# A change to a kernel

A Trainium2 kernel in raw Bass for eight cores. Each change is traced through the code before it is run; then its result is given, and at the end why.

## The inputs

From the reference program:

~~~python
D_MODEL = 1024
BATCH = 1
SEQ = 1024
DEPTH = 1
CHUNK = 64
N_MEM = 256
RMS_EPS = 1e-6
NEG_INF = -1e30
D_FF = 2816
ML_HEADS = 4
ML_DV = D_MODEL // 8
ML_DQK = ML_DV // 2
ML_V_W = ML_HEADS * ML_DV
ML_QK_W = ML_HEADS * ML_DQK
CONV_W = 4
SW_QHEADS = 8
SW_KVHEADS = 2
SW_DH = 64
SW_Q_W = SW_QHEADS * SW_DH
SW_KV_W = SW_KVHEADS * SW_DH
WINDOW = 128
WIN_CHUNKS = WINDOW // CHUNK
ROPE_THETA = 500000.0
ROT_DIM = SW_DH // 4
MX_HEADS = 4
MX_DH = 128
MX_W = MX_HEADS * MX_DH
N_BRANCH = 3
IN_SIZES = (ML_QK_W, ML_QK_W, ML_V_W, ML_HEADS, ML_HEADS, ML_V_W,
            SW_Q_W, SW_KV_W, SW_KV_W, MX_W, N_BRANCH * D_MODEL)
IN_TOTAL = int(sum(IN_SIZES))
IN_SPLITS = [int(s) for s in np.cumsum(IN_SIZES)[:-1]]
kernel_name = "hybrid_mlstm_swa_memattn_macaron"
~~~

The reference program's inputs, by name, type and shape, before any split over the cores:

~~~text
x: float32 [1, 1024, 1024]
mem: float32 [1, 256, 1024]
positions: int32 [1, 1024]
ffn1_norm: float32 [1, 1024]
ffn1_w_in: float32 [1, 1024, 5632]
ffn1_w_out: float32 [1, 2816, 1024]
mix_norm: float32 [1, 1024]
mem_norm: float32 [1, 1024]
w_in: float32 [1, 1024, 5896]
b_gate: float32 [1, 3072]
ml_conv_q: float32 [1, 4, 256]
ml_conv_k: float32 [1, 4, 256]
ml_b_i: float32 [1, 4]
ml_b_f: float32 [1, 4]
ml_out_norm: float32 [1, 512]
sw_q_norm: float32 [1, 64]
sw_k_norm: float32 [1, 64]
sw_sinks: float32 [1, 8]
mx_w_kv: float32 [1, 1024, 1024]
mx_q_norm: float32 [1, 128]
mx_k_norm: float32 [1, 128]
w_br_ml: float32 [1, 512, 1024]
w_br_sw: float32 [1, 512, 1024]
w_br_mx: float32 [1, 512, 1024]
w_out: float32 [1, 1024, 1024]
ffn2_norm: float32 [1, 1024]
ffn2_w_in: float32 [1, 1024, 5632]
ffn2_w_out: float32 [1, 2816, 1024]
~~~

## The kernel

This version passes the check below. Parts that the changes do not touch are left out, as marked.

~~~python
import math
from contextlib import ExitStack
import numpy as np
import concourse.bass as bass
from concourse import mybir
F32 = mybir.dt.float32
F32R = mybir.dt.float32r
I32 = mybir.dt.int32
ALU = mybir.AluOpType
ACT = mybir.ActivationFunctionType
AX = mybir.AxisListType
CORES = 8
P = 128
D = 1024
KD = D // P
# ... lines 16 to 29 left out
MLH = 4
# ... lines 31 to 59 left out
STATE_BANK = (0, 2, 3, 4)
LAST_ROWS = 2 * NPRE
COLS = {}
for _n, _w in (("ffn1", KD), ("mix", KD), ("ffn2", KD), ("mem", KD), ("convq", 8),
               ("convk", 8), ("mlnorm", 4), ("swq", 1), ("swk", 1), ("mxq", 1), ("mxk", 1),
               ("sink", SWH), ("bi", 1), ("bf", 1), ("inv", 1), ("eps", 1), ("id", P)):
    COLS[_n] = (sum(w for _, w in COLS.values()), _w)
NCOL = sum(w for _, w in COLS.values())
# ... lines 68 to 128 left out
UNIT = {_u: _j for _j, _u in enumerate(UNITS)}
# ... lines 130 to 138 left out
OUT_BANK = {P1: 4, P5: 0, P2: 4, P4: 0, P7: 4, P6: 0, P3: 4}
# ... lines 140 to 198 left out
def build(nc, xT, xrows, memT, pos, ceil_d, neg_d, wts, cols_d, const_d, sel_d, bg_d, out):
    with ExitStack() as top:
# ... lines 201 to 241 left out
        third, fourth = ([sb(f"{n}_{part}", [P, 1024], F32R)[:, :] for part in ("hi", "lo")] for n in ("third", "fourth"))
# ... lines 243 to 311 left out
        state_lo = sb_over("state_lo", [P, KD, 2 * P], F32R)
# ... lines 313 to 342 left out
        state_hi = sb_over("state_hi", [P, KD, 2 * P], F32R)
# ... lines 344 to 392 left out
        c_st = kw_flat[:, 0:MLH * 2 * P].rearrange("p (h e) -> p h e", h=MLH)
# ... lines 394 to 414 left out
        bank = [pair[i // 2][:, (i % 2) * HT:(i % 2 + 1) * HT] for i in range(8)]
# ... lines 416 to 444 left out
        state_full, state_rounded, state_split, cst_ready, vs_ready = (
            sem(n) for n in ("state_full", "state_rounded", "state_split", "cst_ready", "vs_ready"))
        cq_squared, sk_squared, sq_scaled, sq_squared, sv_copied = (
            sem(n) for n in ("cq_squared", "sk_squared", "sq_scaled", "sq_squared", "sv_copied"))
# ... lines 449 to 465 left out
        mq_silu, mo_done, em_copied, e_exp, den_abs, d2_ready, t_root = ((ml_by_act, i) for i in range(1, 8))
# ... lines 467 to 498 left out
        def split_lo(eng, n):
            eng.wait_ge(hi_by[hi_engine(n)], HI_COUNT[n])
            hi, lo = split_slot(n)
            done = lo_by[lo_engine(n)]
            if n != B_K:
                eng.tensor_tensor(lo[:, :], raw_of(n)[:, :], hi[:, :], ALU.subtract).then_inc(done, 1)
            else:
                wide_hi, wide_raw = (w.rearrange("p (k n) -> p k n", k=KD) for w in (hi[:, :], raw_of(n)[:, :]))
# ... lines 507 to 723 left out
        def _(pe):
            def passes(dst, w_hi, w_lo, m_hi, m_lo, first, last):
                pe.matmul(dst, w_hi, m_hi, start=first, stop=False)
                pe.matmul(dst, w_hi, m_lo, start=False, stop=False)
                return pe.matmul(dst, w_lo, m_hi, start=False, stop=last)
            def weight(n, c):
                hi, lo = split_slot(n)
                return hi[:, c * P:(c + 1) * P], lo[:, c * P:(c + 1) * P]
            def row_weight(n, c):
                hi, lo = split_slot(n)
                return hi[:, half(c)], lo[:, half(c)]
            def feature_group(dst, n, hi, lo, tokens, before=None):
                for k in range(KD):
                    if before and k == 0:
                        before()
                    mm = passes(dst, *weight(n, k), hi[:, k, tokens], lo[:, k, tokens], k == 0, k == KD - 1)
# ... lines 740 to 758 left out
            def part_of_product(tile, i, k):
                hi, lo = unit_slot(UNIT["in", tile, i])
                w = slice(k * P, (k + 1) * P)
                dst = bank[product_bank(tile, i)]
                pe.matmul(dst, hi[:, w], hs_hi[:, i, k, :], start=k == 0 and i not in CHAINED, stop=False, skip_group_check=True)
                pe.matmul(dst, hi[:, w], hs_lo[:, i, k, :], start=False, stop=False, skip_group_check=True)
                return pe.matmul(dst, lo[:, w], hs_hi[:, i, k, :], start=False, stop=k == 3, skip_group_check=True)
# ... lines 766 to 805 left out
            def gates_group(dst, t):
                w = split_slot(B_K)[0]
                for k in range(KD):
                    pe.wait_ge(h_ready, 8 * t + k + 1)
                    pe.matmul(dst, w[:, k * P:(k + 1) * P], h_hi[:, k, half(t)], start=k == 0, stop=False)
                    mm = pe.matmul(dst, w[:, k * P:(k + 1) * P], h_lo[:, k, half(t)], start=False, stop=k == KD - 1)
                return mm
            def product_out(p, i):
                j = UNIT["out", p, i]
                hi, lo = unit_slot(j)
                pe.wait_ge(unit_ready, j + 1)
                pe.wait_ge(u_ready, U_READY[p, i])
                for d in range(4):
# ... lines 819 to 827 left out
                    dst = bank[OUT_BANK[i] + d]
                    pe.matmul(dst, hi[:, w], us_hi[:, i, :], start=i not in OUT_CHAINED, stop=False, skip_group_check=True)
                    pe.matmul(dst, hi[:, w], us_lo[:, i, :], start=False, stop=False, skip_group_check=True)
                    mm = pe.matmul(dst, lo[:, w], us_hi[:, i, :], start=False, stop=True, skip_group_check=True)
                    if d % 2:
                        mm.then_inc(product_signal(p, i, d // 2)[0], 1)
            def project_plain(p, order):
                early = 4 if p else 0
                def tile_of(o, c):
# ... lines 837 to 839 left out
                    hi, lo = unit_slot(j)
# ... lines 841 to 845 left out
                    return passes(bank[4 + o % 4], hi[:, w], lo[:, w], us_hi[:, i, :], us_lo[:, i, :], c == 0, c == 1)
# ... lines 847 to 933 left out
                mm.then_inc(block_done, 1)
                if b == 1:
                    pe.wait_ge(c_squared, 1)
                    for t in range(2):
                        mm = pe.matmul(bank[t], ones, c_sq[:, half(t)], start=True, stop=True)
                    mm.then_inc(c_sum, 1)
                turn_tokens(3 + b)
            def turn_rows():
                pe.wait_ge(rows_exp, 1)
                pe.wait_ge(rs_ready, 2)
                pe.wait_ge(ht_copied, LAST_ROWS - 1)
                for c in range(NT):
                    pe.transpose(bank[5][:, c * MLH:(c + 1) * MLH], cw[:, c * P:(c + 1) * P], ident[0:4, 0:4])
                    mm = pe.transpose(bank[5][:, NT * MLH + c:NT * MLH + c + 1], rs2[0:1, c // 4, c % 4 * P:(c % 4 + 1) * P], ident[0:1, 0:1])
                mm.then_inc(cw_turned, 1)
            def own_group(into, first, n, first_token, tokens):
                pe.wait_ge(*loaded(n))
                dst = bank[into][:, first:first + tokens]
                at = first_token - (T - WIN)
                for k in range(KD):
                    mm = pe.matmul(dst, raw_of(n)[:, k * P:(k + 1) * P], h_own[:, k, at:at + tokens], start=k == 0, stop=k == KD - 1)
                mm.then_inc(block_done, 1)
            def turn_keys(first, end):
                for t in range(first, end):
                    for f in range(2):
                        c = (t - first) * 2 + f
                        mm = pe.transpose(wide[3][:, c * P:(c + 1) * P], ml_k[:, f, t * P:(t + 1) * P], ident)
                mm.then_inc(kt_turned, 1)
            def turned_state(j):
                for k in (2 * j, 2 * j + 1):
                    dst = bank[STATE_BANK[j]][:, k % 2 * 2 * P:(k % 2 + 1) * 2 * P]
                    for t in range(NPRE):
                        tokens = slice(t * P, (t + 1) * P)
                        mm = passes(dst, h_hi[:, k, tokens], h_lo[:, k, tokens], kw_hi[:, t, :], kw_lo[:, t, :], t == 0, t == NPRE - 1)
                mm.then_inc(state_full, 1)
            pe.wait_ge(h_own_ready, 1)
            pe.wait_ge(c_rms, 1)
            for f in range(4):
                own_group(0, f * P, B_CQ + f, OWN, P)
            own_group(1, 0, B_SK, T - WIN, WIN)
            turn_rows()
            pe.wait_ge(cv_ready, 1)
            for f in range(4):
                own_group(2, f * P, B_SQ + f, OWN, P)
            pe.wait_ge(k_silu, 2)
            pe.wait_ge(ht_copied, LAST_ROWS)
            turn_keys(0, 4)
            n = B_SV
            pe.wait_ge(*loaded(n))
            for w in range(2):
                for k in range(KD):
                    mm = pe.matmul(bank[3][:, w * P:(w + 1) * P], h_own[:, k, 64 * w:64 * w + P], raw_of(n)[:, k * P:(k + 1) * P],
                                   start=k == 0, stop=k == KD - 1)
            mm.then_inc(block_done, 1)
            for f in range(2):
                own_group(4, f * CONVW, B_MQ + f, CONV0, CONVW)
            pe.wait_ge(kw_ready, 1)
            turn_keys(4, NPRE)
            pe.wait_ge(cwt_ready, 1)
            for f in range(4):
                own_group(5, f * P, B_MO + f, OWN, P)
            pe.wait_ge(kw_split, 2)
            pe.wait_ge(cq_squared, 1)
            turned_state(0)
            for f in range(4):
                pe.matmul(bank[6][:, f:f + 1], cq_sq[:, f * P:(f + 1) * P], ones[:, 0:1], start=True, stop=True)
            pe.wait_ge(sq_squared, 1)
            for f in range(4):
                mm = pe.matmul(bank[6][:, 4 + 2 * f:6 + 2 * f], sq_sq[:, f * P:(f + 1) * P], blk2, start=True, stop=True)
            mm.then_inc(stats_done, 1)
            pe.wait_ge(sk_squared, 1)
            pe.matmul(bank[1][:, 256:256 + WIN], blk64, k_sq, start=True, stop=True).then_inc(k_sum, 1)
            turned_state(1)
            pe.wait_ge(sv_copied, 1)
            turned_state(2)
            pe.wait_ge(mq_conv, 2)
            turned_state(3)
            pe.wait_ge(k_rms, 1)
            for f in range(2):
                for t in range(NPRE):
                    pe.matmul(bank[1][:, 2 * P + WIN + f:2 * P + WIN + f + 1], kw[:, t, f * P:(f + 1) * P], rms_t[:, t:t + 1],
                              start=t == 0, stop=t == NPRE - 1)
            pe.wait_ge(own_scaled, 1)
# ... lines 1017 to 1023 stand in the diff
                    passes(bank[2], o_hi[:, k, :], o_lo[:, k, :], hi, lo, k == 0, k == KD - 1)
                for c in range(2):
                    k = 2 * b + c
# ... lines 1027 to 1036 stand in the diff
            pe.matmul(bank[6][:, 256:256 + WIN], perm, k_win[:, :], start=True, stop=True).then_inc(k_swap, 1)
            def gate_group(g):
                dst = bank[g % 2]
                if g >= 2:
                    pe.wait_ge(gate_done, g - 1)
                else:
                    pe.wait_ge((state_split, cst_ready)[g], 1)
                if g == 0:
                    pe.wait_ge(own_scaled, 2)
                for part in (bg_hi, bg_lo):
                    pe.matmul(dst, sel_r[:, g * P:(g + 1) * P], part, start=part is bg_hi, stop=False)
                for b in range(4):
                    n = B_GATE + 4 * g + b
                    pe.wait_ge(*(split_signal(n) if is_split(n) else loaded(n)))
                    for c in range(2):
                        k = 2 * b + c
                        if is_split(n):
                            mm = passes(dst, o_hi[:, k, :], o_lo[:, k, :], *row_weight(n, c), False, False)
                        else:
                            mm = pe.matmul(dst, own[:, k, :], raw_of(n)[:, half(c)], start=False, stop=c == 1)
                    mm.then_inc(block_done, 1)
            gate_group(0)
            pe.wait_ge(mq_conv, 2)
            pe.wait_ge(*mo_done)
            pe.wait_ge(ck_ready, 1)
            for h in range(MXH):
# ... lines 1063 to 1069 stand in the diff
                pe.wait_ge(*mx_prob)
                for h in range(first, end):
                    for c in range(2):
                        mm = pe.transpose(wide[2][:, (2 * h + c) * P:(2 * h + c + 1) * P], p_mx[:, h, c * P:(c + 1) * P], ident)
                return mm
            pe.wait_ge(q_ready, 1)
            pe.wait_ge(k_ready, 1)
            pe.wait_ge(rq_rms, 1)
            pe.wait_ge(cst_ready, 1)
            for g in range(2):
                if g == 1:
                    turn_mx(0, 2)
                pe.matmul(wide[3][:, g * HT:(g + 1) * HT], negrow[0:1, 0:P],
                          negrow[0:1, P:2 * P].unsqueeze(1).broadcast_to([1, 4, P]), start=True, stop=False, skip_group_check=True)
                for c in range(4):
                    for w in range(2):
                        mm = pe.matmul(wide[3][64 * w:64 * w + 64, g * HT + c * P:g * HT + (c + 1) * P],
                                       q_rot[64 * g:64 * g + 64, c, 64 * w:64 * w + 64],
                                       k_win[64 * g:64 * g + 64, 64 * w:64 * w + P], start=False, stop=c == 3 and w == 1,
                                       skip_group_check=True)
            mm.then_inc(sw_by_pe, 1)
            turn_mx(2, MXH).then_inc(mx_by_pe, 1)
            gate_group(2)
            pe.wait_ge(*sw_prob)
            for h in range(SWH):
                mm = pe.transpose(wide[3][:, h * P:(h + 1) * P], p_sw[:, h, :], ident)
            mm.then_inc(sw_by_pe, 1)
            pe.wait_ge(*mx_pt)
            pe.wait_ge(sq_squared, 1)
            for h in range(MXH):
                for c in range(2):
                    mm = pe.matmul(bank[2][:, h * P:(h + 1) * P], cv[:, c, h * P:(h + 1) * P], pt_mx[:, 2 * h + c, :],
                                   start=c == 0, stop=c == 1)
            mm.then_inc(mx_by_pe, 1)
            pe.wait_ge(rws_arg, 1)
            pe.wait_ge(rows_exp, 3)
            for p in range(2):
                pe.matmul(bank[4][:, p * P:(p + 1) * P], sel[0:4, (6 + p) * P:(7 + p) * P], rws[:, 1, :], start=True, stop=True)
            pe.wait_ge(*mq_ready)
            pe.wait_ge(ks_ready, 1)
            for h in range(MLH):
                mm = pe.matmul(bank[5][:, h * P:(h + 1) * P], ks[:, h, :], ml_q[:, h // 2, :], start=True, stop=True)
            mm.then_inc(ml_by_pe, 1)
            gate_group(3)
            pe.wait_ge(*sw_pt)
            b3 = bank[3].rearrange("p (i c) -> p i c", i=4)
            for g in range(2):
                if g == 1:
                    for h in range(MLH):
                        pe.matmul(bank[6][:, h * P:(h + 1) * P], sel[0:4, h * P:(h + 1) * P], rws[:, 0, :], start=True, stop=True)
                for w in range(2):
                    mm = pe.matmul(b3[64 * g:64 * g + 64, :, 64 * w:64 * w + 64], v_win[:, w, 64 * g:64 * g + 64],
                                   pt_sw[:, 4 * g:4 * g + 4, 64 * w:64 * w + 64], start=True, stop=True)
            mm.then_inc(sw_by_pe, 1)
            for h in range(MLH):
                mm = pe.matmul(bank[7][:, h * P:(h + 1) * P], sel[0:4, h * P:(h + 1) * P], rws[:, 2, :], start=True, stop=True)
            mm.then_inc(ml_by_pe, 1)
            gate_group(4)
            pe.wait_ge(*sc_ready)
            pe.wait_ge(*qd_ready)
            pe.wait_ge(vs_ready, 1)
            pe.wait_ge(*y_c_done)
            for h in range(MLH):
                pe.matmul(bank[2][:, h * P:(h + 1) * P], vs[:, h, :], ml_e[:, h * P:(h + 1) * P], start=True, stop=False)
                pe.matmul(bank[2][:, h * P:(h + 1) * P], c_st[:, h, 0:P], qd[:, h // 2, :], start=False, stop=True)
            pe.wait_ge(*y_b_done)
            pe.matmul(bank[3], ones, ml_e, start=True, stop=False, skip_group_check=True)
            for h in range(MLH):
                mm = pe.matmul(bank[3][:, h * P:(h + 1) * P], c_st[:, h, P:2 * P], qd[:, h // 2, :],
                               start=False, stop=h == 3, skip_group_check=True)
            mm.then_inc(ml_by_pe, 1)
            gate_group(5)
            pe.wait_ge(*den_abs)
            pe.wait_ge(*em_copied)
            pe.matmul(bank[6], ones, sqn, start=True, stop=True).then_inc(ml_by_pe, 1)
            for i, (y, y_done) in enumerate(((y_c, y_c_done), (y_b, y_b_done), (y_a, y_a_done))):
                pe.wait_ge(*y_done)
                if i == 1:
                    pe.wait_ge(gate_done, NGATE)
                for t in range(2):
                    dst = bank[(4, 0, 2)[i] + t]
                    for p in range(2):
                        n = B_BR + 4 * i + 2 * t + p
                        pe.wait_ge(*loaded(n))
                        for c in range(2):
                            k = 2 * p + c
                            mm = pe.matmul(dst, y[:, k, :], raw_of(n)[:, half(c)], start=k == 0, stop=k == 3)
# ... lines 1157 to 1224 left out
        def _(act):
# ... lines 1226 to 1434 left out
            act.activation(flat(v_win[:, :, :]), bank[3][:, 0:2 * P], ACT.Copy).then_inc(sv_copied, 1)
# ... lines 1436 to 1443 left out
            def round_state(j):
                act.wait_ge(state_full, j + 1)
                act.activation(flat(state_hi[:, 2 * j:2 * j + 2, :]), bank[STATE_BANK[j]], ACT.Copy).then_inc(state_rounded, 1)
# ... lines 1447 to 1542 left out
        def _(dve):
# ... lines 1544 to 1615 left out
            def to_sum(dst, tile, i, other):
                made(tile, i)
                dve.tensor_tensor(dst, product_of(tile, i), other, ALU.add).then_inc(summed, 1)
# ... lines 1619 to 1797 left out
                                                   ALU.mult, ALU.add)
                    if tap:
                        chain(ins)
                ins.then_inc(conv_done, 1)
            dve.wait_ge(cw_turned, 1)
            dve.tensor_copy(rst[:, :], bank[5][:, NT * MLH:NT * (MLH + 1)])
            chain(dve.tensor_copy(flat(cwt[:, :, :]), bank[5][:, 0:NT * MLH]))
            chain(dve.tensor_tensor(cwr[:, :, :], cwt[:, :, :], rst[:, :].unsqueeze(2).broadcast_to([P, NT, MLH]), ALU.mult))
            dve.reciprocal(rms_t[:, :], rst[:, :]).then_inc(cwt_ready, 1)
            dve.wait_ge(rows_exp, 3)
            dve.wait_ge(k_silu, 2)
            dve.sem_inc(r1_done, 1)
            def weigh_keys(part):
                tokens = (slice(0, 4), slice(4, NPRE))[part]
                n = tokens.stop - tokens.start
                by_head = kw[:, tokens, :].rearrange("p t (h e) -> p (t h) e", h=MLH)
                turned = wide[3][:, 0:n * 2 * P].rearrange("p (a e) -> p a e", e=64)
                w = cwr[:, tokens, :].rearrange("p t h -> p (t h)").unsqueeze(2).broadcast_to([P, n * MLH, 64])
                dve.wait_ge(kt_turned, part + 1)
                dve.tensor_tensor(by_head, turned, w, ALU.mult).then_inc(kw_ready, 1)
            def split_state(j):
                dve.wait_ge(state_rounded, j + 1)
                dve.tensor_tensor(flat(state_lo[:, 2 * j:2 * j + 2, :]), bank[STATE_BANK[j]], flat(state_hi[:, 2 * j:2 * j + 2, :]),
                                  ALU.subtract).then_inc(state_split, 1)
            weigh_keys(0)
            chain(dve.tensor_scalar(gains[:, 0:1], col("swq"), 64 ** -0.5, None, ALU.mult))
            chain(dve.scalar_tensor_tensor(gains[:, 1:2], col("mxq"), float(P) ** -0.5, col("mxk"), ALU.mult, ALU.mult))
            chain(dve.memset(ks[:, :, :], 0.0))
            for o in range(2):
                r = 64 * o
                ins = dve.tensor_copy(ks[r:r + 64, o:MLH:2, :], ml_k[r:r + 64, :, OWN:T])
            ins.then_inc(ks_ready, 1)
            dve.wait_ge(own_hi, 1)
            dve.tensor_tensor(o_lo[:, :, :], own, o_hi[:, :, :], ALU.subtract).then_inc(own_scaled, 1)
            weigh_keys(1)
            dve.wait_ge(block_done, B_SQ + 4)
            dve.tensor_scalar(flat(q_sw[:, :, :]), bank[2], gains[:, 0:1], None, ALU.mult).then_inc(sq_scaled, 1)
            dve.wait_ge(own_in, 64)
            chain(dve.tensor_copy(angle, pos_i))
            chain(dve.tensor_scalar(angle, angle, col("inv"), None, ALU.mult))
            for table, turn in ((rope_s, 0.0), (rope_c, 0.25)):
                chain(dve.tensor_scalar(turns, angle, 1.0 / (2 * math.pi), turn, ALU.mult, ALU.add))
                chain(dve.tensor_scalar(turns, turns, ROUND, ROUND, ALU.add, ALU.subtract))
                src = angle
                for part in (PI2_A, PI2_B, PI2_C):
                    chain(dve.scalar_tensor_tensor(table[:, :], turns, -part, src, ALU.mult, ALU.add))
                    src = table[:, :]
                chain(dve.tensor_scalar(table[:, :], table[:, :], 2 * math.pi * turn, PI_IN, ALU.add, ALU.min))
                dve.tensor_scalar(table[:, :], table[:, :], -PI_IN, None, ALU.max).then_inc(sin_arg, 1)
            dve.wait_ge(c_rms, 1)
            chain(dve.reciprocal(c_rstd, c_rstd))
            dve.wait_ge(c_squared, 1)
            dve.scalar_tensor_tensor(flat(ck[:, :, :]), flat(ck[:, :, :]), gains[:, 1:2], c_rstd, ALU.mult, ALU.mult).then_inc(ck_ready, 1)
            dve.wait_ge(block_done, B_MQ + 2)
            for f in range(2):
                for tap in (3, 2, 1, 0):
                    src = bank[4][:, f * CONVW + 1 + tap:f * CONVW + 1 + tap + P]
                    w = col("convq", 4 * f + tap)
                    if tap == 3:
                        chain(dve.tensor_scalar(q_acc[:, f, :], src, w, None, ALU.mult))
                    else:
                        ins = dve.scalar_tensor_tensor(q_acc[:, f, :], src, w, q_acc[:, f, :], ALU.mult, ALU.add)
                        if tap:
                            chain(ins)
                ins.then_inc(mq_conv, 1)
            split_state(0)
            dve.wait_ge(rq_rms, 1)
            chain(dve.reciprocal(rq[:, :], rq[:, :]))
            dve.wait_ge(k_rms, 1)
            chain(dve.reciprocal(k_rstd, k_rstd))
            dve.scalar_tensor_tensor(k_win[:, :], k_win[:, :], col("swk"), k_rstd, ALU.mult, ALU.mult).then_inc(k_norm, 1)
            split_state(1)
            dve.wait_ge(*mq_silu)
            dve.tensor_scalar(ml_q[:, :, :], ml_q[:, :, :], 64 ** -0.5, None, ALU.mult).then_inc(ml_by_dve, 1)
            split_state(2)
            split_state(3)
            dve.wait_ge(own_hi, 3)
            dve.tensor_tensor(bg_lo, bg[:, :], bg_hi, ALU.subtract).then_inc(own_scaled, 1)
            dve_splits(dve, *G(0, 0, 2))
            dve.wait_ge(block_done, B_V + 4)
# ... lines 1878 to 1885 stand in the diff
            dve.tensor_copy(vs_flat, bank[2]).then_inc(vs_ready, 1)
            dve.wait_ge(k_swap, 1)
            dve.wait_ge(rope_ready, 2)
            dve.wait_ge(k_norm, 1)
            chain(dve.tensor_tensor(k_tmp, bank[6][:, 256:256 + WIN], rope_s[:, :], ALU.mult))
            chain(dve.tensor_tensor(k_win[:, :], k_win[:, :], rope_c[:, :], ALU.mult))
            dve.tensor_tensor(k_win[:, :], k_win[:, :], k_tmp, ALU.add).then_inc(k_ready, 1)
            dve_splits(dve, *G(0, 2, 4))
            dve.wait_ge(*mo_done)
            chain(dve.tensor_tensor(y_a[:, :, :], y_a[:, :, :], row_of("mlnorm").unsqueeze(2).broadcast_to([P, 4, P]), ALU.mult))
            dve_splits(dve, *G(1, 0, 2))
            dve.wait_ge(*mx_scores)
            chain(dve.tensor_reduce(m_mx[:, :], wide[2].rearrange("p (h k) -> p h k", h=MXH), AX.X, ALU.max))
            dve.scalar_tensor_tensor(nb_mx[:, :], m_mx[:, :], -1.0, rq[:, 0:4], ALU.mult, ALU.mult).then_inc(mx_by_dve, 1)
            dve.wait_ge(q_swap, 1)
            own_s, own_c = (t[:, WIN - P:WIN].unsqueeze(1).broadcast_to([P, 4, P]) for t in (rope_s, rope_c))
            dve.tensor_tensor(by_tile(q_tmp), by_tile(bank[3]), own_s, ALU.mult)
            dve.wait_ge(sq_scaled, 1)
            chain(dve.tensor_tensor(q_rot[:, :, :], q_sw[:, :, :], own_c, ALU.mult))
            dve.tensor_tensor(q_rot[:, :, :], q_rot[:, :, :], by_tile(q_tmp), ALU.add).then_inc(q_ready, 1)
            dve_splits(dve, *G(1, 2, 4))
            dve.wait_ge(*mx_exp)
            chain(dve.reciprocal(ri_mx[:, :], sum_mx[:, :]))
            dve.tensor_tensor(p_mx[:, :, :], p_mx[:, :, :], ri_mx[:, :].unsqueeze(2).broadcast_to([P, MXH, NMEM]), ALU.mult
                              ).then_inc(mx_by_dve, 1)
            dve_splits(dve, *G(2, 0, 3))
            dve.wait_ge(*sw_scores)
            chain(dve.tensor_reduce(m_sw[:, :], wide[3].rearrange("p (h k) -> p h k", h=SWH), AX.X, ALU.max))
            by_group = m_sw[:, :].rearrange("p (g i) -> p g i", g=2)
            chain(dve.tensor_tensor(by_group, by_group, rq[:, 4:12].rearrange("p (i g) -> p g i", g=2), ALU.mult))
            sink = row_of("sink")
            chain(dve.tensor_tensor(m_sw[:, :], m_sw[:, :], sink, ALU.max))
            chain(dve.tensor_scalar(nb_sw[:, :], m_sw[:, :], -1.0, None, ALU.mult))
            dve.tensor_tensor(es_in[:, :], sink, m_sw[:, :], ALU.subtract).then_inc(sw_by_dve, 1)
            dve_splits(dve, *G(2, 3, 4))
            dve.wait_ge(*sw_exp)
            chain(dve.tensor_tensor(sum_sw[:, :], sum_sw[:, :], es[:, :], ALU.add))
            chain(dve.reciprocal(ri_sw[:, :], sum_sw[:, :]))
            dve.tensor_tensor(p_sw[:, :, :], p_sw[:, :, :], ri_sw[:, :].unsqueeze(2).broadcast_to([P, SWH, P]), ALU.mult
                              ).then_inc(sw_by_dve, 1)
            dve_splits(dve, *G(3, 0, 3))
            dve.wait_ge(*kq_done)
            dve.wait_ge(cst_ready, 1)
            dve.tensor_tensor(qd, ml_q[:, :, :], by_tile(bank[4][:, 0:2 * P]), ALU.mult).then_inc(ml_by_dve, 1)
            dve_splits(dve, *G(3, 3, 4))
            dve_splits(dve, *G(4, 0, 3))
            dve.wait_ge(*b_rows)
            for h in range(MLH):
                ins = dve.tensor_scalar(ml_e[:, h * P:(h + 1) * P], bank[6][:, h * P:(h + 1) * P], cwt[:, NT - 1, h:h + 1], 0.0, ALU.add, ALU.min)
            ins.then_inc(ml_by_dve, 1)
            dve.wait_ge(*e_exp)
            chain(dve.tensor_tensor(by_tile(ml_e), by_tile(ml_e), mask.unsqueeze(1).broadcast_to([P, MLH, P]), ALU.mult))
            dve.tensor_tensor(ml_e, ml_e, bank[5], ALU.mult).then_inc(ml_by_dve, 1)
            dve_splits(dve, *G(4, 3, 4))
            dve_splits(dve, *G(5, 0, 3))
            dve.wait_ge(*den_abs)
            dve.wait_ge(*em_copied)
            dve.tensor_tensor(em_sb, em_sb, dabs, ALU.max).then_inc(ml_by_dve, 1)
            dve_splits(dve, *G(5, 3, 4))
            dve.wait_ge(*ms_done)
            dve.wait_ge(*d2_ready)
            chain(dve.scalar_tensor_tensor(t_sb, bank[6], 1.0 / P, em_sb, ALU.mult, ALU.add))
            dve.tensor_scalar(t_sb, t_sb, 2.0 ** -116, 2.0 ** 117, ALU.max, ALU.min).then_inc(ml_by_dve, 1)
            dve.wait_ge(*t_root)
            chain(dve.reciprocal(t_sb, t_sb))
            chain(dve.tensor_tensor(num_sb, num_sb, t_sb, ALU.mult))
            dve.tensor_tensor(flat(y_a[:, :, :]), flat(y_a[:, :, :]), num_sb, ALU.mult).then_inc(ml_by_dve, 1)
            def gated_product(dst, gate, src):
                return dve.tensor_tensor(dst, gates[:, gate, :], src, ALU.mult)
            dve.wait_ge(gate_done, NGATE)
            for t in range(2):
                dve.wait_ge(block_done, B_BR + 4 + 2 * t + 2)
                gated_product(mg[:, t, :], 4 + t, bank[4 + t])
                chain(gated_product(mtmp[:, t, :], 2 + t, bank[t]))
                chain(dve.tensor_tensor(mg[:, t, :], mg[:, t, :], mtmp[:, t, :], ALU.add))
            for t in range(2):
                dve.wait_ge(block_done, B_BR + 8 + 2 * t + 2)
                chain(gated_product(mtmp[:, t, :], t, bank[2 + t]))
                dve.tensor_tensor(mg[:, t, :], mg[:, t, :], mtmp[:, t, :], ALU.add).then_inc(gated, 1)
            dve_splits(dve, B_FFN2, B_FFN2 + 6)
# ... lines 1966 to 2119 left out
~~~

## The check

Each version is built for the chip and then run in the instruction-level simulator with its race detector on. The run must end, and the outputs must be finite and agree with the reference within bounds. A version can fail by a data race, a semaphore race, a deadlock, NaN or inf, wrong values, a read of memory that it has not written, or a refusal by the build. The simulator fills memory that was never written with NaN and refuses most reads of bytes that still belong to an earlier tile.

## Change 1, to the kernel above

~~~diff
--- before.py
+++ after.py
@@ -1017,7 +1017,7 @@
             for b in range(4):
                 n = B_V + b
                 pe.wait_ge(*split_signal(n))
-                pe.wait_ge(state_split, max(b + 1, 2))
+                pe.wait_ge(state_split, max(b + 1, 3))
                 for c in range(2):
                     k = 2 * b + c
                     hi, lo = row_weight(n, c)
@@ -1027,10 +1027,10 @@
                     hi, lo = row_weight(n, c)
                     for f in range(2):
                         heads, values = slice(f * P, (f + 1) * P), slice(f * 2 * P, (f + 1) * 2 * P)
-                        dst = bank[7][:, values]
-                        pe.matmul(dst, state_hi[:, k, heads], hi[:, values], start=k == 0, stop=False, skip_group_check=True)
-                        pe.matmul(dst, state_hi[:, k, heads], lo[:, values], start=False, stop=False, skip_group_check=True)
-                        mm = pe.matmul(dst, state_lo[:, k, heads], hi[:, values], start=False, stop=k == KD - 1, skip_group_check=True)
+                        dst = bank[(7, 3)[f]][:, 0:2 * P]
+                        pe.matmul(dst, state_hi[:, k, heads], hi[:, values], start=k == 0, stop=False)
+                        pe.matmul(dst, state_hi[:, k, heads], lo[:, values], start=False, stop=False)
+                        mm = pe.matmul(dst, state_lo[:, k, heads], hi[:, values], start=False, stop=k == KD - 1)
                 mm.then_inc(block_done, 1)
             pe.wait_ge(k_norm, 1)
             pe.wait_ge(rq_rms, 1)
@@ -1063,7 +1063,7 @@
                 mm = pe.matmul(wide[2][:, h * NMEM:(h + 1) * NMEM], q_mx[:, h, :], ck[:, h, :], start=True, stop=True)
             mm.then_inc(mx_by_pe, 1)
             pe.wait_ge(sq_scaled, 1)
-            pe.wait_ge(sv_copied, 1)
+            pe.wait_ge(cst_ready, 1)
             pe.matmul(bank[3], perm, flat(q_sw[:, :, :]), start=True, stop=True).then_inc(q_swap, 1)
             gate_group(1)
             def turn_mx(first, end):
@@ -1878,8 +1878,8 @@
             chain(dve.memset(c_st, 0.0))
             for h in range(MLH):
                 r, f = 64 * (h % 2), h // 2
-                c = f * 2 * P + h % 2 * P
-                dve.tensor_copy(c_st[r:r + 64, h, 0:P], bank[7][r:r + 64, c:c + P])
+                c = h % 2 * P
+                dve.tensor_copy(c_st[r:r + 64, h, 0:P], bank[(7, 3)[f]][r:r + 64, c:c + P])
                 n = 2 * P + WIN + f
                 ins = dve.tensor_copy(c_st[r:r + 64, h, P:2 * P], bank[1][r:r + 64, n:n + 1].broadcast_to([64, P]))
             ins.then_inc(cst_ready, 1)
~~~

### Trace

1. Hunks in order.
   - PE, V loop, wait: the `state_split` threshold for trips b=0,1 rises from 2 to 3.
   - PE, V loop, state product: the f=1 half moves from `bank[7]` columns 256:512 to `bank[3]` columns 0:256. The f=0 half stays in `bank[7]` 0:256. `skip_group_check` goes from three matmuls.
   - PE before `q_swap`: the `sv_copied` wait becomes `cst_ready` 1.
   - DVE: the copies into `c_st` read `bank[(7, 3)[f]]` with `c = h % 2 * P`.

2. Threshold by trip: `max(b + 1, 3)` gives 3, 3, 3, 4 where it gave 2, 2, 3, 4. `state_split` rises once per `split_state(j)`, and every call is on DVE, j = 0..3 in order. So 3 can be met only by the third call. `STATE_BANK = (0, 2, 3, 4)` makes j=2 bank 3. That call does `dve.wait_ge(state_rounded, j + 1)`, then reads `bank[STATE_BANK[j]]` and increments on that same instruction. The value 3 therefore follows DVE's read of bank 3, and also ACT's, because ACT's `round_state(2)` carries the third `state_rounded` increment.

3. Does anything else still hold bank 3 when trip b=0, k=0 writes it? Earlier `B_SV` fills columns 0:256, and ACT empties them with `act.activation(flat(v_win...), bank[3][:, 0:2 * P], ...)`, incrementing `sv_copied`. PE waits on `sv_copied` before `turned_state(2)`, which is ahead of the V loop on the same queue. `turn_keys` uses `wide[3]`, which by the `bank` definition covers pair 3, banks 6 and 7. The printed gate groups use `bank[g % 2]`, that is 0 and 1. The loop's own value product is in `bank[2]`. Bank 3 has no remaining reader in the printed lines once step 2's wait passes.

4. Could the higher threshold deadlock at b=0? PE issues `turned_state(2)` and `turned_state(3)` before the loop, so `state_full` reaches 4 without the loop. On DVE, between `split_state(1)` and `split_state(2)`, the only wait is `*mq_silu`, an ACT signal fed by `mq_conv`. DVE raises `mq_conv` to 2 before `split_state(0)`, and PE has itself waited for that 2 before `turned_state(3)`. The DVE waits further up (`rq_rms`, `k_rms`) are met from sums PE has already issued; PE waits on `k_rms` ahead of the loop too. ACT's order around `round_state(2)` and the silu is left out. A cycle would need ACT to wait there for B_V block 0 or 1, and no printed line shows such a wait. DVE's side does not depend on the loop.

5. Accumulation bits. Trip b=0, c=0 is k=0: f=0 starts in bank 7 and f=1 starts in bank 3. k=1 adds to both. A middle trip, b=2, adds k=4 and 5. b=3 ends with k=7 and stop on the third pass. The Trainium skill's PSUM page states that a starting matmul clears the written bits of the whole 2 KiB bank over the quadrants it writes. Each half is now alone in its bank, so neither start touches the other's bits. The bank 2 group has its own start at k=0, also alone. Under that page's rule the old layout would have cleared f=0's bits in bank 7; the new one no longer shares a bank.

6. Does dropping `skip_group_check` expose an overlapping group? Open together are bank 2, bank 7 and bank 3, one group each. Earlier groups in bank 3 (`B_SV`, `turned_state(2)`) end with stop at their last matmul. Bank 7 previously held transposes from `turn_keys`. `bank[6]` groups are another bank. The new groups stop at `k == KD - 1` = 7, and their only reader comes after that. No second open group lies in either bank.

7. Shapes: `state_hi[:, k, heads]` is 128 wide and `hi[:, values]` is 256 wide, so the output is [128, 256], which fits `0:2 * P` (1 KiB of a bank). The dtypes and operand engines are unchanged.

8. Reader indices. h=0: f=0, r=0, c=0 in bank 7. h=1: r=64, c=128 in bank 7. h=2: f=1, r=0, c=0 in bank 3. h=3: r=64, c=128 in bank 3. The f=1 product takes heads columns 128:256 and values 256:512, so its local row block 64 and column block 128 belong to head 3. This matches. DVE reads after `block_done` reaches `B_V + 4`, incremented by the last f=1 matmul. The tensor engine page states that matmuls complete in program order, so the bank 7 and bank 2 products are finished as well.

9. Next writer of bank 3: `pe.matmul(bank[3], perm, flat(q_sw...))`, now behind `cst_ready` 1. That increment is on the h=3 copy out of `bank[1]`; the bank 3 copies for h=2 and h=3 come before it in DVE's queue. The skill's VectorE page says the next op starts only when the pipe has emptied, unless it is not held. Both bank 3 reads precede the increment in the FIFO, and the final copy comes after them, so their sources are consumed. The bank 7 reads stand under the same signal, as `wide[3]` is rewritten only after `cst_ready`.

10. Is the removed `sv_copied` wait needed? PE already waited for it before `turned_state(2)`, and the semaphore is not lowered in the printed lines. Its reader is ordered. `sq_scaled` still guards `q_sw`.

11. Can `cst_ready` hang PE there? DVE reaches it after `block_done` `B_V + 4`, `own_hi` 3 and `dve_splits(dve, *G(0, 0, 2))`, before its own wait on `q_swap`. Gate group 0 is issued earlier on PE and needs those splits already. `gate_group(1)`, directly after `q_swap`, waits for `cst_ready` 1 through `(state_split, cst_ready)[g]`. The wait therefore moves one matmul earlier, and DVE needs nothing from that matmul before the increment.

12. Weighing: the riskiest new access is the k=0 write to bank 3 while state group 2 might still be read. `max(b + 1, 3)` closes it, and `cst_ready` closes the later overwrite. The residue is the unprinted ACT order around `round_state(2)`, which could only matter as a hang. The forecast is a pass.

Verdict before the run: it passes the check (chance of passing: 88 in 100).

### Result

The version passed the check. It also gave the right result on a Trainium2 chip.

## Why change 1 passed

A near version failed with a data race:

~~~text
PsumBankConflict: PSUM bank conflict (core 0): PE WRITE(pair2) and the earlier DVE READ(pair2) both use PSUM bank 5, partitions 0-31, and nothing orders them: the earlier instruction is DVE instruction #628 and engine PE is only synchronized with DVE instructions through #622.
Prior Instruction I-10222 : DVE TensorCopy out=[dt.float32@kw_set+512:[[1792, 64], [1, 128]]] in=[dt.float32@pair2_set+512:[[1024, 64], [1, 128]]] 
[cut]
~~~

From that version to this one:

~~~diff
--- before.py
+++ after.py
@@ -1015,9 +1015,8 @@
                               start=t == 0, stop=t == NPRE - 1)
             pe.wait_ge(own_scaled, 1)
-            pe.wait_ge(*mo_done)
             for b in range(4):
                 n = B_V + b
                 pe.wait_ge(*split_signal(n))
-                pe.wait_ge(state_split, max(b + 1, 2))
+                pe.wait_ge(state_split, max(b + 1, 3))
                 for c in range(2):
                     k = 2 * b + c
@@ -1029,5 +1028,5 @@
                     for f in range(2):
                         heads, values = slice(f * P, (f + 1) * P), slice(f * 2 * P, (f + 1) * 2 * P)
-                        dst = bank[(7, 5)[f]][:, 0:2 * P]
+                        dst = bank[(7, 3)[f]][:, 0:2 * P]
                         pe.matmul(dst, state_hi[:, k, heads], hi[:, values], start=k == 0, stop=False)
                         pe.matmul(dst, state_hi[:, k, heads], lo[:, values], start=False, stop=False)
@@ -1065,5 +1064,5 @@
             mm.then_inc(mx_by_pe, 1)
             pe.wait_ge(sq_scaled, 1)
-            pe.wait_ge(sv_copied, 1)
+            pe.wait_ge(cst_ready, 1)
             pe.matmul(bank[3], perm, flat(q_sw[:, :, :]), start=True, stop=True).then_inc(q_swap, 1)
             gate_group(1)
@@ -1881,5 +1880,5 @@
                 r, f = 64 * (h % 2), h // 2
                 c = h % 2 * P
-                dve.tensor_copy(c_st[r:r + 64, h, 0:P], bank[(7, 5)[f]][r:r + 64, c:c + P])
+                dve.tensor_copy(c_st[r:r + 64, h, 0:P], bank[(7, 3)[f]][r:r + 64, c:c + P])
                 n = 2 * P + WIN + f
                 ins = dve.tensor_copy(c_st[r:r + 64, h, P:2 * P], bank[1][r:r + 64, n:n + 1].broadcast_to([64, P]))
~~~

The change holds because both ends of the new use of bank 3 are ordered. At the start, `pe.wait_ge(state_split, max(b + 1, 3))` puts the first f=1 matmul after DVE's subtract has read state group 2 from bank 3. `sv_copied` was already waited for before `turned_state(2)`. At the end, `pe.wait_ge(cst_ready, 1)` stands before the `q_swap` matmul into `bank[3]`, and `cst_ready` is raised on the h=3 copy out of `bank[1]`, queued after both bank 3 copies.

The near version put f=1 in bank 5 and had no such wait at the end. The message's DVE TensorCopy reads pair2 at +512 (bank 5) into `kw_set+512`, which is `c_st[0:64, 2, 0:P]`: the h=2 copy of `bank[(7, 5)[f]]`. The printed part of the message does not name the PE instruction. In the printed lines the `wide[2]` score matmuls are the only PE writes to bank 5 between the V loop and the `cst_ready` wait in `gate_group(1)`; they wait for `mq_conv`, `mo_done` and `ck_ready` but not `cst_ready`. Those score lines also stand in the kernel before the change, where f=1 was read from bank 7, so nothing was pending in bank 5.

The deciding rule, from the message and the PSUM page, is that two engines' accesses to one bank and quadrant must be ordered, reads included.

The trace in hindsight. The forecast was right. Steps 2 and 9 decided it: `state_split` 3 orders the first write to bank 3, `cst_ready` the later overwrite.

Step 9 has one false phrase: "`wide[3]` is rewritten only after `cst_ready`". By step 3, `wide[3]` covers banks 6 and 7, and the `k_swap` matmul writes `bank[6]` columns from 256 before PE waits for `cst_ready`. The claim holds for bank 7, which is what the copies read.

Step 4 rested on ACT's left-out order around `round_state(2)`, step 11 on the left-out split helpers; the passing run settles both doubts about a hang. Step 5's remark that the old layout clears f=0's bits follows the PSUM page; the old layout passed the check, and no run of it on a chip is shown.

To carry over. When half of a product moves to another PSUM bank, check both ends: that the bank's last reader is waited for before the first write, and that the next writer of that bank, including one that reaches it through a two-bank view, waits for the new reader.
